# A change to a kernel

A Trainium2 kernel in raw Bass. Each change is traced through the code before it is run; then its result is given, and at the end why.

## The inputs

From the reference program:

~~~python
D_MODEL = 1024
BATCH = 1
SEQ = 512
DEPTH = 2
HEAD_DIM = 64
N_HEADS = 16
DIL_WINDOWS = (128, 512, 2048)
DIL_RATES = (1, 4, 16)
N_DIL = 3
N_KV_HEADS = 2
CMP_STRIDE = 16
CMP_LEN = 32
CMP_HIDDEN = 128
SEL_BLOCK = 64
N_SELECT = 16
SLIDE_WINDOW = 512
D_FF = 2816
Q_BLOCK = 128
ROPE_THETA = 10000.0
EPS = 1e-6
DEPTH_2 = 1
D_MIX = D_MODEL
D_LRU = D_MIX // 2
D_CONV = D_MIX - D_LRU
LRU_HEADS = 8
LRU_HEAD_DIM = D_LRU // LRU_HEADS
LRU_CONV_WIDTH = 4
LRU_C = 8.0
LRU_A_MIN = 0.9
LRU_A_MAX = 0.999
CONV_GROUPS = 8
CONV_GROUP_DIM = D_CONV // CONV_GROUPS
CONF_KERNEL = 31
PEER_HEADS = 8
PEER_N_KEYS = 128
PEER_N_EXPERTS = PEER_N_KEYS ** 2
PEER_D_QUERY = 256
PEER_HALF = PEER_D_QUERY // 2
PEER_TOPK = 16
PEER_BLOCK = 128
_drawn_inputs = setup_inputs
def setup_inputs(seed=0):
    out = dict(first_inputs(seed))
    for name, value in second_inputs(seed + 1).items():
        if name != "x":
            out[name + "_2"] = value
    return out
def setup_inputs(seed=0):
    import zlib
    import numpy as np
    out = dict(_drawn_inputs(seed))
    spreads = {}
    factors = {'a_q_gain': 6.881,
     'a_k_gain': 7.149,
     'kv_norm_g': 4.644,
     'kv_k_gain': 8.0,
     'b_q_gain': 8.0,
     'lru_b_rg_2': 36.591,
     'lru_b_ig_2': 7.661,
     'conf_norm_g_2': 13.964,
     'conf_norm_b_2': 15.289,
     'beta_lru_2': 17.473,
     'beta_conv_2': 18.682,
     'ffn_norm_g_2': 15.642,
     'final_norm_g_2': 8.694,
     'mix_norm_g_2': 2.744}
    for name, (base, spread) in spreads.items():
        noise = np.random.default_rng([zlib.crc32(name.encode()), seed]).standard_normal(out[name].shape)
        drawn = base * np.exp(spread * noise) if base else spread * noise
        out[name] = __import__('jax').numpy.asarray(drawn.astype(out[name].dtype))
    for name, factor in factors.items():
        out[name] = (out[name] * factor).astype(out[name].dtype)
    return out
~~~

## The kernel

This version passes the check below. Parts that the changes do not touch are left out, as marked.

~~~python
import concourse.bass as bass
import numpy as np
from concourse import mybir
from contextlib import ExitStack
F32 = mybir.dt.float32
F32R = mybir.dt.float32r
BF16 = mybir.dt.bfloat16
U32 = mybir.dt.uint32
ALU = mybir.AluOpType
ACT = mybir.ActivationFunctionType
AX = mybir.AxisListType
P = 128
T = 512
D = 1024
KT = D // P
DFF = 2816
FT = DFF // P
HD = 64
NH = 16
# ... lines 20 to 30 left out
COLS = dict(norm_g=48, b_ada=160, kv_g=8, mix_g=8, lconv_w=16, lconv_b=4, b_rg=8, b_ig=8, lam=8,
# ... lines 32 to 39 left out
def scratch(k, ctx, name, shape, dt=F32):
    k.made += 1
    return ctx.enter_context(k.nc.sbuf_tensor(f"{name}_{k.made}", shape, dt))
# ... lines 43 to 63 left out
def split_hi(k, i, c):
    if isinstance(i, int) and i * 2 + c >= N_SLABS:
        return
    k.nc.scalar.wait_ge(k.raw_in[c % 2], 16 * (i + c // 2 + 1))
    k.nc.scalar.wait_ge(k.slab_used, 2 * i + c + 1)
    k.nc.scalar.activation(k.whi[:, c % 2, :], k.raw[:, c % 2, :], ACT.Copy).then_inc(k.hi_in, 1)
def split_lo(k, i, c):
    if isinstance(i, int) and i * 2 + c >= N_SLABS:
        return
    nc = k.nc
    nc.vector.wait_ge(k.hi_in, 2 * i + c + 1)
    nc.vector.tensor_tensor(k.wlo[:, c % 2, :], k.raw[:, c % 2, :], k.whi[:, c % 2, :].bitcast(F32),
                            ALU.subtract).then_inc(k.raw_free, 1)
# ... lines 77 to 80 left out
def slab_ready(k, i, c):
    k.nc.tensor.wait_ge(k.raw_free, 2 * i + c + 3)
def mm3(k, out, slot, col, rhs_hi, rhs_lo, start, stop, m=P):
    mm = k.nc.tensor.matmul
    hi, lo = k.whi[:, slot, col:col + m], k.wlo[:, slot, col:col + m]
    mm(out, hi, rhs_hi, start=start, stop=False)
    mm(out, hi, rhs_lo, start=False, stop=False)
    return mm(out, lo, rhs_hi, start=False, stop=stop)
def mm3_moving(k, out, x_hi, x_lo, slot, col, n, start, stop):
    mm = k.nc.tensor.matmul
    hi, lo = k.whi[:, slot, col:col + n], k.wlo[:, slot, col:col + n]
    mm(out, x_hi, hi, start=start, stop=False)
    mm(out, x_hi, lo, start=False, stop=False)
    return mm(out, x_lo, hi, start=False, stop=stop)
# ... lines 95 to 97 left out
class Ada:
# ... lines 99 to 117 left out
    def credit(self, ve):
        ve.sem_inc(self.s["used"], self.ring)
    def add(self, i, m):
        k, ve = self.k, self.k.nc.vector
        ve.wait_ge(self.slot_in[m % self.ring], 16 * (4 * i + self.loaded + m // self.ring + 1))
        slot = self.slots[m % self.ring]
        ve.scalar_tensor_tensor(slot, slot, 1.0, self.c, ALU.mult, ALU.mult,
                                accum_out=k.mod[:, bass.ds(16 * i + m + 8 * self.base, 1)]).then_inc(self.s["used"], 1)
    def columns(self, i, half):
        k, ve = self.k, self.k.nc.vector
        ve.wait_ge(self.s["used"], 16 * i + 8 * half + 8 + self.ring)
        at = bass.ds(16 * i + 8 * (half + self.base), KT)
# ... lines 130 to 132 left out
    def gains(self, groups):
        k, ve = self.k, self.k.nc.vector
# ... lines 135 to 148 left out
        ins.then_inc(self.s["cols"], 1)
def stage_init(k, d):
    nc = k.nc
    with ExitStack() as ctx:
# ... lines 153 to 157 left out
        def _(sp):
            sp.dma_start(k.h[:], d["x"]).then_inc(const, 16)
            sp.dma_start(k.cols[:], d["cols"]).then_inc(par_in, 16)
            sp.dma_start(k.ident[:], d["ident"]).then_inc(const, 16)
            sp.wait_ge(const, 32)
            sp.sem_inc(k.n["h"], KT)
# ... lines 164 to 180 left out
        def _(pe):
            pe.sem_inc(k.slab_used, 2)
# ... lines 183 to 186 left out
        def _(ve):
            ve.sem_inc(k.raw_free, 2)
# ... lines 189 to 205 left out
SUM_BANK = 7
def norm_square(k, act, n, t, ring, total=None):
# ... lines 208 to 213 left out
    k.nc.scalar.activation(total if total is not None and n == 0 else ring[:, n % 2, :], k.h[:, t, :], ACT.Square)\
        .then_inc(k.n["sq"], 1)
def norm_add(k, ve, n, ring, total):
    ve.wait_ge(k.n["sq"], KT * k.norms + n + 1)
# ... lines 218 to 222 left out
        k.nc.tensor.matmul(bank(k, b), x, w, start=True, stop=True)
def norm_total(k, pe, total, rb=SUM_BANK):
# ... lines 225 to 229 left out
        last = k.nc.tensor.matmul(bank(k, SUM_BANK, 1, b), total[:, b * P:(b + 1) * P], k.ones[:, 0:1],
                                  start=b == 0, stop=b == NB - 1)
# ... lines 232 to 234 left out
def norm_sum(k, pe, n, ring):
    pe.wait_ge(k.n["sq"], KT * k.norms + n + 1)
    for b in range(NB):
        last = k.nc.tensor.matmul(bank(k, SUM_BANK, 1, b), ring[:, n % 2, b * P:(b + 1) * P], k.ones[:, 0:1],
                                  start=n == 0 and b == 0, stop=n == KT - 1 and b == NB - 1)
    last.then_inc(k.n["summed"], 1)
def norm_warm(k, act):
    k.nc.scalar.activation(k.r4[:, 2, 0:1], k.ident[:, 0:1], ACT.Sqrt)
def norm_std(k, act):
    act.wait_ge(k.n["summed"], KT * k.norms + KT)
    k.nc.scalar.activation(k.r4[:, 0, :], bank(k, SUM_BANK, NB), ACT.Sqrt, scale=1.0 / D, bias=k.eps[:, 0:1])\
# ... lines 246 to 250 left out
    V = k.nc.vector
    ve.wait_ge(k.n["std"], k.norms + 1)
    V.reciprocal(k.r4[:, 1, :], k.r4[:, 0, :]).then_inc(k.n["r4"], 1)
def norm_spread(k, pe, rb, norms):
    pe.wait_ge(k.n["r4"], norms)
    for b in range(NB):
# ... lines 257 to 299 stand in the diff
def mm3_tile_moving(k, pe, t, outs, slot, c, n):
    mm = k.nc.tensor.matmul
    pe.wait_ge(k.n["hi"], KT * k.heads + t + 1)
    for r, out in enumerate(outs):
        x = k.xh[:, t, r * P:(r + 1) * P]
        mm(out, x, k.whi[:, slot, c:c + n], start=t == 0, stop=False)
        mm(out, x, k.wlo[:, slot, c:c + n], start=False, stop=False)
    norm_tile(k, pe, t)
    for r, out in enumerate(outs):
        last = mm(out, k.xl[:, t, r * P:(r + 1) * P], k.whi[:, slot, c:c + n], start=False, stop=t == KT - 1)
    return last
def stage_ffn(k, name, norm, gate, d=None, ada_base=None):
# ... lines 312 to 316 left out
    with ExitStack() as ctx:
        hh = scratch(k, ctx, "hid_hi", [P, FT, T], F32R)
        hl = scratch(k, ctx, "hid_lo", [P, FT, T], F32R)
        sil = scratch(k, ctx, "silu", [P, 2, T], F32)
# ... lines 321 to 344 left out
        def _(act):
            def up(i, c, it):
                act.wait_ge(k.slab_used, 2 * i + f + c + 3)
                act.wait_ge(hid_lo, 2 * i + c + 1)
                nc.scalar.activation(sil[:, c % 2, :], bank(k, c % 2), ACT.Silu).then_inc(silu_ready, 1)
                act.wait_ge(prod_ready, 2 * i + c + 3)
# ... lines 351 to 357 stand in the diff
            two_step(act, n_out - 1, lambda i, c: split_hi(k, i, c), f + n_in + 2)
            norm_warm(k, act)
            for n, m in enumerate(LAST):
                norm_square(k, act, n, m, sil, total)
            if f > 0:
                split_hi(k, 0, f + n_in + n_out + 1)
            norm_std(k, act)
        @blk.vector
        def _(ve):
            ve.sem_inc(prod_ready, 2)
            ve.sem_inc(hid_lo, 2)
            if ada:
                ada.credit(ve)
            def up(i, c, it):
# ... lines 372 to 376 left out
                nc.vector.tensor_tensor(sil[:, c % 2, :], sil[:, c % 2, :], bank(k, 2 + c % 2),
                                        ALU.mult).then_inc(prod_ready, 1)
                ve.wait_ge(hid_hi, 2 * i + c + 1)
                nc.vector.tensor_tensor(hl[:, bass.ds(2 * i + c, 1), :], sil[:, c % 2:c % 2 + 1, :],
                                        hh[:, bass.ds(2 * i + c, 1), :].bitcast(F32), ALU.subtract).then_inc(hid_lo, 1)
# ... lines 382 to 388 stand in the diff
            if ada:
                ada.gains(6)
            two_step(ve, n_out - 1, lambda i, c: split_lo(k, i, c), f + n_in + 2)
            if ada:
                ve.wait_ge(ada.s["cols"], 1)
            for n, m in enumerate(LAST):
                if n < KT - 1:
                    ve.wait_ge(y_ready, n + 1)
                else:
                    ve.wait_ge(k.slab_used, f + n_in + n_out + 2)
                nc.vector.scalar_tensor_tensor(k.h[:, m, :], bank(k, m), gate[:, m:m + 1], k.h[:, m, :],
                                               ALU.mult, ALU.add).then_inc(k.n["h"], 1)
                if n > 1:
                    norm_add(k, ve, n - 1, sil, total)
            norm_add(k, ve, KT - 1, sil, total)
            norm_rinv(k, ve)
            if name in ("ffn01", "ffn11"):
                split_lo(k, 0, f + n_in + n_out + 1)
        @blk.tensor
        def _(pe):
            def up(i, c, it, first=False):
                slab_ready(k, i, f + c)
                pe.wait_ge(prod_ready, 2 * i + c + 1)
                for kt in range(KT if first else 0):
                    last = mm3_tile(k, pe, kt, [bank(k, c % 2), bank(k, 2 + c % 2)], (f + c) % 2,
                                    [kt * 256, kt * 256 + P])
                for half in range(0 if first else 2):
                    for kt in range(KT):
# ... lines 417 to 427 stand in the diff
                    up(3 * i + 3, c, i + 1)
            for c in range(18, n_in):
                up(0, c, None)
            def down(i, c, first=False, last_one=False):
                slab_ready(k, i, f + n_in + c)
                for n, m in enumerate((4, 5, 6, 7, 0, 1, 2, 3) if first else LAST if last_one else range(KT)):
# ... lines 434 to 444 left out
                    if last_one:
                        last.then_inc(y_ready if n < KT - 1 else k.slab_used, 1)
                if last_one:
                    norm_total(k, pe, total)
                else:
                    last.then_inc(k.slab_used, 1)
# ... lines 451 to 455 left out
def bank(k, b, n=T, at=0):
    return k.ps[:, b * T + at:b * T + at + n]
def heads(ap, n=8):
# ... lines 459 to 465 left out
def stage_project_dilated(k, d, hf, norm, qkT, vt, vw, mask):
    nc = k.nc
    f = FIRST["qkv"] + 18 * hf
    with ExitStack() as ctx:
        def sb(name, shape, dt=F32):
            return scratch(k, ctx, name, shape, dt)
        sq, a, b = (sb("dp_" + n, [P, T]) for n in ("sq", "a", "b"))
# ... lines 473 to 480 left out
        def wait_proj(eng, g, c, r):
            if r < NB - 1:
                eng.wait_ge(s["proj"], 9 * g + 3 * c + r + 1)
            else:
                eng.wait_ge(k.slab_used, 6 * g + f + 2 * c + 1 + 3)
# ... lines 486 to 496 left out
        def _(gp):
            gp.wait_ge(s["freed"], 16)
# ... lines 499 to 505 left out
        def _(pe):
            pe.sem_inc(s["tr"], 4)
            def group(g, first=False):
                for c in range(3):
                    for part in range(2):
                        slab_ready(k, 3 * g, f + 2 * c + part)
                        early = first and c == 0 and part == 0
                        for q in range(4 if early else 0):
                            if q == 0:
                                pe.wait_ge(s["freed"], 12 * g + NB)
                            last = mm3_tile_moving(k, pe, q, [bank(k, r) for r in range(NB)], f % 2, q * T, T)
                        for r in range(NB):
                            if part == 0 and not early:
                                pe.wait_ge(s["freed"], 12 * g + 4 * c + r + 1)
# ... lines 520 to 528 left out
                        last.then_inc(k.slab_used, 1)
                        if part == 0 and c > 0:
                            for r in range(NB):
                                n = 8 * g + 4 * (c - 1) + r
                                pe.wait_ge(s["rot"], n + 1)
                                pe.wait_ge(s["trc"], n + 1)
# ... lines 535 to 547 left out
        def _(act):
            act.sem_inc(s["trc"], 4)
            def group(g, first=False):
                for c in range(3):
                    if not (first and c == 0):
                        split_hi(k, 3 * g, f + 2 * c + 1)
                    if c > 0:
                        for r in range(NB):
                            act.wait_ge(s["tr"], 8 * g + 4 * (c - 1) + r + 5)
                            dst = qkT[:, c - 1, bass.ds(g, 1), :, r * P:(r + 1) * P].rearrange("p a h m -> p (a h) m")
                            nc.scalar.activation(dst, heads(bank(k, 4 + r), 4), ACT.Copy).then_inc(s["trc"], 1)
                    split_hi(k, 3 * g, f + 2 * c + 2)
                    for r in range(NB if c < 2 else 0):
                        n = 8 * g + 4 * c + r
                        wait_proj(act, g, c, r)
                        nc.scalar.activation(sq[:], bank(k, r), ACT.Square).then_inc(s["sq"], 1)
# ... lines 564 to 574 left out
        def _(ve):
            V = nc.vector
            ve.sem_inc(s["freed"], 4)
            def group(g, first=False):
                for c in range(3):
                    if not (first and c == 0):
                        split_lo(k, 3 * g, f + 2 * c + 1)
                    if c == 2:
                        split_lo(k, 3 * g, f + 2 * c + 2)
                        for r in range(NB):
                            wait_proj(ve, g, c, r)
                            V.tensor_copy(vt[:, bass.ds(g, 1), r, :].rearrange("p a n -> p (a n)"),
                                          bank(k, r)).then_inc(s["freed"], 1)
                        continue
                    gain = gains[:, bass.ds(g + 3 * c, 1), :]
# ... lines 590 to 592 left out
                    V.tensor_tensor(tab[:, :, 1, 32:64], rope[:, :, 1, 32:64],
                                    gain[:, :, 0:32].to_broadcast([P, NB, 32]), ALU.mult).then_inc(s["tab"], 1)
                    split_lo(k, 3 * g, f + 2 * c + 2)
                    ve.wait_ge(s["tab"], 2 * g + c + 1)
                    for r in range(NB + 1):
                        n = 8 * g + 4 * c + r
                        if r < NB:
                            ve.wait_ge(s["sq"], n + 1)
                            V.tensor_reduce(ss[:], heads(sq[:]), AX.X, ALU.add).then_inc(s["chain"], 1)
                            ve.wait_ge(s["chain"], 2 * n + 1)
                            V.tensor_scalar(ss[:], ss[:], 1.0 / HD, EPS, ALU.mult, ALU.add).then_inc(s["var"], 1)
                        if r > 0:
                            before = heads(t[:, (r - 1) % 2, :])
                            ve.wait_ge(s["freed"], 12 * g + 4 * c + r + 4)
                            V.tensor_tensor(heads(a[:]), before, over_heads(tab[:, r - 1, 0, :]), ALU.mult)
                        if r < NB:
# ... lines 609 to 611 left out
                            V.tensor_tensor(heads(t[:, r % 2, :]), heads(bank(k, r)), rinv[:].unsqueeze(2).to_broadcast([P, 8, HD]),
                                            ALU.mult).then_inc(s["freed"], 1)
# ... lines 614 to 633 left out
def stage_attend_dilated(k, d, hf, qkT, vt, vw, mask):
    nc = k.nc
    U = 4 * NB
    with ExitStack() as ctx:
# ... lines 638 to 662 left out
        def _(pe):
# ... lines 664 to 680 left out
            def turn(u, h2):
                v = 2 * u + h2
                pe.wait_ge(s["scaled"], v + 1)
# ... lines 684 to 757 left out
        def _(ve):
# ... lines 759 to 769 left out
            def scaled(u, h2):
                v = 2 * u + h2
                ve.wait_ge(s["exp"], v + 1)
                V.reciprocal(w[:, u % 3, h2:h2 + 1], den[:, u % 3, h2:h2 + 1]).then_inc(s["w"], 1)
                ve.wait_ge(s["w"], v + 1)
                V.tensor_scalar(sm[:, u % 3, h2, :], sm[:, u % 3, h2, :], w[:, u % 3, h2:h2 + 1], None, ALU.mult)\
                    .then_inc(s["scaled"], 1)
# ... lines 777 to 794 left out
def stage_out_projection(k, name, gate, permuted=False, attention=True, saved=False, lru=None, rb=SUM_BANK):
    nc = k.nc
    f = FIRST[name]
    with ExitStack() as ctx:
# ... lines 799 to 813 left out
        def _(pe):
# ... lines 815 to 818 left out
            if lru is not None:
                slab_ready(k, 0, f)
                for kt in (4, 5, 6, 7, 0, 1, 2, 3):
                    if kt < 4:
                        pe.wait_ge(s["lo"], kt + 1)
                    for half in range(2):
                        last = mm3(k, out(half), f % 2, kt * 256 + half * P, k.xh[:, kt, :], k.xl[:, kt, :],
                                   kt == 4, kt == 3)
                        if kt == 3:
                            last.then_inc(k.slab_used if half else s["y"], 1)
            for c in range(0 if lru is None else 1, 4):
                slab_ready(k, 0, f + c)
                for half in range(2):
                    m = 2 * c + half
                    if attention and m == 0:
                        pe.wait_ge(s["lo"], KT)
# ... lines 835 to 837 left out
                    last.then_inc(k.slab_used if half else s["y"], 1)
            norm_total(k, pe, total, rb)
        @blk.scalar
        def _(act):
            for kt in range(KT if attention else 0):
                act.wait_ge(s["tr"], kt + 1)
                nc.scalar.activation(k.xh[:, kt, :], bank(k, kt), ACT.Copy).then_inc(s["hi"], 1)
            for kt in range(0 if lru is None else 4):
                act.wait_ge(s["scaled"], kt + 1)
                nc.scalar.activation(k.xh[:, kt, :], lru[:, kt, :], ACT.Copy).then_inc(s["hi"], 1)
# ... lines 848 to 857 left out
        def _(ve):
            for kt in range(KT if attention else 0):
                ve.wait_ge(s["hi"], kt + 1)
                nc.vector.tensor_tensor(k.xl[:, kt, :], bank(k, kt), k.xh[:, kt, :].bitcast(F32), ALU.subtract)\
                    .then_inc(s["lo"], 1)
            def low(kt):
                ve.wait_ge(s["hi"], kt + 1)
                nc.vector.tensor_tensor(k.xl[:, kt, :], lru[:, kt, :], k.xh[:, kt, :].bitcast(F32), ALU.subtract)\
                    .then_inc(s["lo"], 1)
            for kt in range(0 if lru is None else 4):
                nc.vector.scalar_tensor_tensor(lru[:, kt, :], lru[:, kt, :], col(k, "beta_l", kt), bank(k, LRU_SPREAD),
                                               ALU.mult, ALU.mult).then_inc(s["scaled"], 1)
# ... lines 870 to 873 left out
            for c in range(4):
                split_lo(k, 0, f + 1 + c)
                for half in range(2):
                    m = 2 * c + half
                    ve.wait_ge(*((k.slab_used, f + c + 3) if half else (s["y"], c + 1)))
# ... lines 879 to 891 left out
                    elif half == 0 and c == 1:
# ... lines 893 to 896 left out
            split_lo(k, 0, f + 5)
    k.norms += 1
def stage_dilated(k, d, norm, gate):
    nc = k.nc
    with ExitStack() as ctx:
        qkT = scratch(k, ctx, "qkT", [P, 2, 3, 4, T], F32)
        v = scratch(k, ctx, "v_tok", [P, 2 + 3 * NB, T], F32)
        vt = v[:, 2:, :].rearrange("p (g r) n -> p g r n", g=3)
        vw = v[:, 0:6, :].rearrange("p (w j) n -> p w j n", w=3)
        mask = scratch(k, ctx, "mask_dil", [P, NB, T], F32)
        for hf in range(2):
# ... lines 908 to 914 stand in the diff
    with ExitStack() as ctx:
        def sb(name, shape, dt=F32):
            return scratch(k, ctx, name, shape, dt)
        w1, w2 = sb("phi1", [P, 2, 16, P]), sb("phi2", [P, 2, HD])
        pos = sb("cmp_pos", [P, 2, 32])
        ct = sb("cmp_t", [P, 2, T])
        win = sb("cmp_win", [P, 2, 16, 2, NC])
        hid = sb("cmp_hid", [P, 4, NC])
        rope, gains = sb("kv_rope", [P, NB, 2, HD]), sb("kv_gains", [P, 3, HD])
        sq, t, a, b, rot = (sb("kv_" + n, [P, NB, 2, HD]) for n in ("sq", "t", "a", "b", "rot"))
        st = sb("kv_st", [P, 2, 8])
        kT, vn = sb("nsa_kT", [HD, 2, 2, T]), sb("nsa_v", [P, 2, NB, P])
        kcT, vc = sb("nsa_kcT", [HD, 2, 31]), sb("nsa_vc", [31, 2, HD])
        s = signals(k, ctx, "kv_", ("const", "ct", "hid", "sq", "std", "kt", "win", "red", "var", "rinv", "tn", "gn", "mul", "rot",
              "freed", "ph1", "tr", "ph2", "trc", "kc", "vc", "kept"))
# ... lines 930 to 936 stand in the diff
                             (rope[:], d["rope_nat"]), (gains[:], d["gains"][:, 7:10, :])):
                sp.dma_start(dst, src).then_inc(s["const"], 16)
            for c in range(3):
                load_slab(k, sp, 0, f + 2 + c)
            sp.wait_ge(s["freed"], 2)
            sp.dma_start(k.kv_dram["vn"], vn[:]).then_inc(s["kept"], 16)
            sp.wait_ge(s["kt"], 4)
            sp.dma_start(k.kv_dram["kT"], kT[:]).then_inc(s["kept"], 16)
            sp.wait_ge(s["vc"], 1)
            sp.dma_start(k.kv_dram["vc"], vc[:]).then_inc(s["kept"], 16)
# ... lines 947 to 955 stand in the diff
            last.then_inc(k.slab_used, 1)
            for c in (1, 2):
                slab_ready(k, 0, f + c)
                if c == 2:
                    pe.wait_ge(s["freed"], 1)
                for r in range(NB):
                    for kt in range(KT):
                        last = mm3_moving(k, k.ps[:, r * T:r * T + 256], k.xh[:, kt, r * P:(r + 1) * P],
                                          k.xl[:, kt, r * P:(r + 1) * P], (f + c) % 2, kt * 256, 256,
                                          kt == 0, kt == KT - 1)
                last.then_inc(k.slab_used, 1)
                if c == 1:
                    pe.wait_ge(s["const"], 80)
                    pe.wait_ge(s["win"], 1)
                    for i in range(2):
                        for l in range(16):
                            last = nc.tensor.matmul(bank(k, 6, 2 * NC, i * 64), w1[:, i, l, :],
# ... lines 973 to 978 left out
                for h in range(2):
                    for r in range(NB):
                        last = nc.tensor.transpose(k.ps[0:HD, (4 + h) * T + r * P:(4 + h) * T + (r + 1) * P],
                                                   rot[:, r, h, :], k.ident[:])
                last.then_inc(s["tr"], 1)
# ... lines 984 to 997 stand in the diff
            act.wait_ge(k.slab_used, f + 3)
            nc.scalar.activation(ct[:], k.ps[:, 4 * T:6 * T].rearrange("p (i t) -> p i t", i=2),
                                 ACT.Copy).then_inc(s["ct"], 1)
            split_hi(k, 0, f + 2)
            for c in (1, 2):
                act.wait_ge(k.slab_used, f + c + 3)
                nc.scalar.activation(sq[:].rearrange("p r h d -> p r (h d)"), tok(0, P), ACT.Square)\
# ... lines 1005 to 1010 stand in the diff
                        nc.scalar.activation(hid[:, 2 * i:2 * i + 2, :].rearrange("p h c -> p (h c)"),
                                             bank(k, 6, 2 * NC, i * 64), ACT.Silu).then_inc(s["hid"], 1)
                act.wait_ge(s["tr"], c)
                for h in range(2):
                    nc.scalar.activation(kT[:, c - 1, h, :], k.ps[0:HD, (4 + h) * T:(5 + h) * T], ACT.Copy)\
# ... lines 1016 to 1029 stand in the diff
            norm_low(k, ve, ct, mod[0], mod[1], SUM_BANK)
            ve.wait_ge(s["const"], 80)
            ve.wait_ge(s["ct"], 1)
            blocks = ct[:].rearrange("p i (c l) -> p i l c", l=16)
            for i in range(2):
                for part in range(2):
                    for odd in range(2):
                        for h in range(2):
                            src = slice(HD * h, HD * h + HD)
                            last = V.tensor_tensor(win[HD * odd:HD * odd + HD, i, 8 * part:8 * part + 8, h, :],
                                                   blocks[src, i, odd::2, part:part + NC],
                                                   pos[src, i, 16 * part + odd:16 * part + 16:2].unsqueeze(2)
                                                   .to_broadcast([HD, 8, NC]), ALU.add)
            last.then_inc(s["win"], 1)
            split_lo(k, 0, f + 2)
            def norm(c, rows, squares, source, dest, stat, gain):
                ve.wait_ge(s["sq"], c)
# ... lines 1047 to 1057 left out
                V.tensor_tensor(dest.rearrange("p r h d -> p (r h) d") if len(dest.shape) == 4 else dest,
                                dest.rearrange("p r h d -> p (r h) d") if len(dest.shape) == 4 else dest,
                                gain, ALU.mult).then_inc(s["gn"], 1)
            for c in (1, 2):
                norm(c, P, sq[:].rearrange("p r h d -> p (r h) d"),
                     tok(0, P).rearrange("p r (h d) -> p r h d", h=2), t[:], (st[:, 0, :], st[:, 1, :]),
                     over_heads(gains[:, c, :]))
                V.tensor_copy(vn[:, c - 1, :, :], tok(P, P)).then_inc(s["freed"], 1)
                ve.wait_ge(s["gn"], c)
                both = lambda ap: ap.unsqueeze(2).to_broadcast([P, NB, 2, ap.shape[2]])
                V.tensor_tensor(a[:], t[:], both(rope[:, :, 0, :]), ALU.mult)
                V.tensor_tensor(b[:, :, :, 0:32], t[:, :, :, 32:64], both(rope[:, :, 1, 0:32]), ALU.mult)
                V.tensor_tensor(b[:, :, :, 32:64], t[:, :, :, 0:32], both(rope[:, :, 1, 32:64]), ALU.mult)\
                    .then_inc(s["mul"], 1)
                ve.wait_ge(s["mul"], c)
                if c == 2:
                    ve.wait_ge(s["tr"], 1)
# ... lines 1075 to 1084 stand in the diff
def stage_project_nsa(k, d, norm, qT, gates, rs, kk, kc, vz, vcb, qs, causal, mcmp):
    nc = k.nc
    f = FIRST["wq"]
    with ExitStack() as ctx:
        def sb(name, shape, dt=F32):
            return scratch(k, ctx, name, shape, dt)
        sq, a, b = (sb("nq_" + n, [P, T]) for n in ("sq", "a", "b"))
# ... lines 1092 to 1099 left out
        s = signals(k, ctx, "nq_", ("zero", "keys", "keys_hi", "keys_lo", "const", "proj", "sq", "red", "var", "std", "freed", "mul",
              "q", "q0", "tr", "trc", "tab", "wgh", "wgl", "gates", "gT", "gtr", "gcopy", "kept", "masks", "qhi0", "qhi"))
        blk = ctx.enter_context(nc.Block(no_gpsimd_drain=True))
        def wait_proj(eng, c, r):
            eng.wait_ge(*((s["proj"], 3 * c + r + 1) if r < 3 else (k.slab_used, f + 2 * c + 4)))
        @blk.sync
        def _(sp):
# ... lines 1107 to 1118 left out
            for h in range(2):
                sp.dma_start(vcb[32 * h:32 * h + 31, :, HD * h:HD * h + HD], k.kv_dram["vc"]).then_inc(s["kept"], 16)
# ... lines 1121 to 1129 left out
        def _(gp):
# ... lines 1131 to 1134 left out
            gp.wait_ge(s["trc"], 8)
# ... lines 1136 to 1140 left out
        def _(pe):
            def transposes(c):
                for r in range(NB):
                    pe.wait_ge(s["q0"], 4 * c + r + 1)
                    for i in range(2):
# ... lines 1146 to 1148 left out
                        if n >= 4:
                            pe.wait_ge(s["trc"], n - 3)
# ... lines 1151 to 1155 left out
            for c in range(2):
                for part in range(2):
# ... lines 1158 to 1161 left out
                    for r in range(NB):
                        if part == 0 and c == 1:
                            pe.wait_ge(s["freed"], r + 1)
# ... lines 1165 to 1174 left out
                    last.then_inc(k.slab_used, 1)
# ... lines 1176 to 1192 left out
        def _(act):
            def copies(first, last):
                for n in range(first, last):
                    c, (r, i) = n // 8, divmod(n % 8, 2)
                    act.wait_ge(s["tr"], n + 1)
                    nc.scalar.activation(qT[:, i, 4 * c:4 * c + 4, r * P:(r + 1) * P], heads(bank(k, 4 + n % 4), 4),
                                         ACT.Copy, scale=1.0 if i else gain_row[:, 0:1]).then_inc(s["trc"], 1)
# ... lines 1200 to 1202 left out
            for c in range(2):
                if c == 1:
                    act.wait_ge(s["gates"], 1)
                    act.wait_ge(s["tab"], 1)
                    nc.scalar.activation(gT, k.ps[0:48, 4 * T:5 * T], ACT.Sigmoid).then_inc(s["gT"], 1)
# ... lines 1208 to 1213 left out
                    act.wait_ge(s["trc"], 8)
# ... lines 1215 to 1220 left out
                for r in range(NB):
# ... lines 1222 to 1230 left out
                    nc.scalar.activation(sq[:], bank(k, r), ACT.Square).then_inc(s["sq"], 1)
# ... lines 1232 to 1237 left out
        def _(ve):
# ... lines 1239 to 1246 left out
            for c in range(2):
# ... lines 1248 to 1256 left out
                for r in range(NB):
                    n = 4 * c + r
                    raw = heads(bank(k, r))
                    ve.wait_ge(s["sq"], n + 1)
                    V.tensor_reduce(ss[:, r, 8 * c:8 * c + 8], heads(sq[:]), AX.X, ALU.add).then_inc(s["red"], 1)
# ... lines 1262 to 1265 left out
                    rope_mul(V, raw, heads(a[:]), heads(b[:]), tab[:, r, 0, :], tab[:, r, 1, :]).then_inc(s["mul"], 1)
                    ve.wait_ge(s["mul"], n + 1)
                    ve.sem_inc(s["freed"], 1)
# ... lines 1269 to 1279 left out
def stage_attend_nsa(k, d, qT, gates, rs, kk, kc, vz, vcb, qs, causal, mcmp):
    nc = k.nc
    NC, G, PAIRS = 32, 2 * NH, NH // 2
    with ExitStack() as ctx:
# ... lines 1284 to 1324 left out
        def _(pe):
# ... lines 1326 to 1353 left out
            def turn(g, c):
                if c == 0:
                    pe.wait_ge(s["scaled"], g + 1)
# ... lines 1357 to 1388 left out
            for g in range(-4, G + 1):
                ahead, now, turned = g + 4 < G, 0 <= g < G, 0 <= g + 1 < G
# ... lines 1391 to 1418 left out
        def _(act):
# ... lines 1420 to 1440 left out
            def copy_c(p):
# ... lines 1442 to 1445 left out
                A(ptc[:, p % 2, :], k.ps[0:2 * NC, (2 + n % 4) * T:(3 + n % 4) * T], ACT.Copy).then_inc(s["copied"], 1)
# ... lines 1447 to 1469 left out
        def _(ve):
# ... lines 1471 to 1544 left out
            for g in range(-4, G):
                scaling, ahead, compressed = 0 <= g + 2 < G, g + 4 < G, g % 4 == 3 and g + 1 < G
# ... lines 1547 to 1599 left out
    V = k.nc.vector
# ... lines 1601 to 1609 left out
    V = k.nc.vector
# ... lines 1611 to 1629 left out
    V = k.nc.vector
# ... lines 1631 to 1633 left out
    for n, (tap, to, at, size) in enumerate(((0, 2, 0, T - 2), (1, 1, 0, T - 1), (3, 0, 1, T - 1))):
# ... lines 1635 to 1737 left out
def stage_branches(k, z, y, glu, acc, diag, xc, wgt, gones, rows, sel, ls, mx):
    nc = k.nc
    with ExitStack() as ctx:
# ... lines 1741 to 1879 left out
        def _(ve):
# ... lines 1881 to 1909 left out
            def scaled(t):
                ve.wait_ge(s["spc"], 1)
                V.scalar_tensor_tensor(y[:, 4 + t, :], y[:, 4 + t, :], col(k, "beta_c", t), bank(k, CONV_SPREAD),
                                       ALU.mult, ALU.mult).then_inc(s["scaled"], 1)
# ... lines 1914 to 1972 left out
AT_V = 8 + N_U
# ... lines 1974 to 1994 left out
def stage_peer(k, d, norm, out):
# ... lines 1996 to 1998 left out
    PAIRS = 4 * 16 + 12 * 4
    with ExitStack() as ctx:
# ... lines 2001 to 2032 left out
        with ExitStack() as part:
# ... lines 2034 to 2038 left out
            sq, ot, gain = sb("px_sq", [P, D]), sb("px_o", [P, 2, D]), sb("px_gain", [P, D])
# ... lines 2040 to 2060 left out
        def value_steps(eng, body, between=None):
# ... lines 2062 to 2179 left out
        def keys_of(pe, h, j, i, n, between=None):
# ... lines 2181 to 2197 left out
        def values(pe, h, j, first=False, final=False):
            pe.wait_ge(s["lo"], 4 * h + 2 * j + 2)
            slab_ready(k, h, f + AT_V + j)
            slot = (f + AT_V + j) % 2
            for r in ((2, 0, 1) if first else range(NBD)):
# ... lines 2203 to 2205 left out
                for dh in range(2):
                    for half in range(2):
                        at = half * D + dh * T
                        hi, lo = gh[:, j % 2, half, tok], gl[:, j % 2, half, tok]
# ... lines 2210 to 2218 left out
        def _(pe):
# ... lines 2220 to 2246 left out
            def last_step(n):
                def between(half):
# ... lines 2249 to 2268 left out
        def _(act):
# ... lines 2270 to 2304 left out
            def his(h, j):
                for half in range(2):
# ... lines 2307 to 2309 left out
                    A(gh[:, j % 2, half, :], pd[:, half, :], ACT.Copy).then_inc(s["hi"], 1)
            norm_high(k, act, norm_ring, norm[1])
            query_copy(0, 0, f)
            act.sem_inc(s["g"], 4)
# ... lines 2314 to 2338 left out
            act.sem_inc(s["act_a"], 1)
# ... lines 2340 to 2384 left out
            for n, r in enumerate(ORDER):
                act.wait_ge(s["sum"], n + 1)
                A(sq[:], h_tok[:, r, :], ACT.Square, accum_out=fin[:, 0, r:r + 1]).then_inc(s["sq"], 1)
# ... lines 2388 to 2390 left out
        def _(ve):
# ... lines 2392 to 2397 left out
            tiles = [(r, h) for r in range(NB) for h in range(2)]
# ... lines 2399 to 2482 left out
            def products(h, j):
                V.wait_ge(a_in[j % 2], 16 * h + 16 * (j // 2) + 16)
                for half in range(2):
                    if half == 0 and not (isinstance(h, int) and 2 * h + j < 1):
                        V.wait_ge(s["lo"], 4 * h + 2 * j)
# ... lines 2488 to 2507 left out
            def lows(h, j):
                for half in range(2):
                    V.wait_ge(s["hi"], 4 * h + 2 * j + half + 1)
                    V.tensor_tensor(gl[:, j % 2, half, :], pd[:, half, :], gh[:, j % 2, half, :].bitcast(F32),
                                    ALU.subtract).then_inc(s["lo"], 1)
            ve.sem_inc(s["ch"], 2 * STEPS)
# ... lines 2514 to 2534 left out
            ve.sem_inc(s["chained"], 1)
# ... lines 2536 to 2594 left out
            def add(n):
# ... lines 2596 to 2601 left out
                V.tensor_tensor(h_tok[:, r, :], h_tok[:, r, :], k.ps[:, 2 * r * T:2 * (r + 1) * T], ALU.add).then_inc(s["sum"], 1)
            def finish(n):
                r = ORDER[n]
                ve.wait_ge(s["sq"], n + 1)
# ... lines 2606 to 2613 left out
            ve.wait_ge(s["gain"], 16)
# ... lines 2615 to 2671 left out
def build(nc, d, out):
# ... lines 2673 to 2675 left out
    with ExitStack() as ctx:
        def sb(name, shape, dt=F32):
            return ctx.enter_context(nc.sbuf_tensor(name, shape, dt))
        k.cols = sb("cols", [P, N_COLS])
        k.mod = sb("mod", [P, COLS["b_ada"]])
        k.gain = sb("gain", [P, 56])
        k.gate = sb("gate", [P, 48])
        k.ident = sb("ident", [P, P])
# ... lines 2684 to 2693 left out
        k.ps = ctx.enter_context(nc.psum_tensor("ps", [P, 8 * T], F32))
# ... lines 2695 to 2701 left out
        k.slab_used = ctx.enter_context(nc.semaphore("slab_used"))
        k.norms = k.heads = 0
        k.n = {n: ctx.enter_context(nc.semaphore("norm_" + n)) for n in
               ("h", "sq", "summed", "std", "r4", "r", "scaled", "hi", "lo")}
        k.w_dram = d["slabs"]
        k.h_dram = nc.dram_tensor("h_dram", [P, KT * T], F32).ap()
        k.kv_dram = {n: nc.dram_tensor(f"{n}_dram", shape, F32).ap() for n, shape in (
            ("kT", [HD, 2, 2, T]), ("vn", [P, 2, NB, P]), ("kcT", [HD, 2, 31]), ("vc", [31, 2, HD]))}
# ... lines 2710 to 2712 left out
        def ga(l, s):
            return k.gain[:, 24 * l + 8 * s:24 * l + 8 * s + 8], k.mod[:, shift_of(l, s):shift_of(l, s) + 8]
        def gt(l, s):
            return k.gate[:, 24 * l + 8 * s:24 * l + 8 * s + 8]
        stages = [
            lambda: stage_init(k, d),
# ... lines 2719 to 2725 stand in the diff
            lambda: stage_mixer(k, d, (col(k, "mix_g", 0, 8), None)),
            lambda: stage_peer(k, d, (col(k, "ffn_g", 0, 8), None), out),
        ]
        for stage in stages:
            stage()
def layouts(np, x, c, norm_g, w_ada, b_ada, ffn_w_in, ffn_w_out, a_w_qkv, a_q_gain, a_k_gain, a_w_o, kv_norm_g,
# ... lines 2732 to 2736 left out
    def tiles(v):
# ... lines 2738 to 2745 left out
    def put(name, a, at=0):
# ... lines 2747 to 2767 left out
    cols = dict(norm_g=tiles(norm_g), b_ada=np.concatenate(
# ... lines 2769 to 2774 left out
    a = dict(
        x=np.asarray(x, f)[0].T.reshape(KT, P, T).transpose(1, 0, 2),
        cols=np.concatenate([cols[n] for n in COLS], 1),
        ident=np.eye(P, dtype=f), c_rows=np.broadcast_to(np.asarray(c, f), (P, D)), w_ada=np.concatenate(ada, 0), slabs=slabs,
# ... lines 2779 to 2792 left out
~~~

## The check

Each version is built for the chip and then run in the instruction-level simulator with its race detector on. The run must end, and the outputs must be finite and agree with the reference within bounds. A version can fail by a data race, a semaphore race, a deadlock, NaN or inf, wrong values, a read of memory that it has not written, or a refusal by the build. The simulator fills memory that was never written with NaN and refuses most reads of bytes that still belong to an earlier tile.

## Change 1, to the kernel above

~~~diff
--- before.py
+++ after.py
@@ -257,43 +257,45 @@
         last = k.nc.tensor.matmul(bank(k, rb, P, b * P), k.r4[:, 1, b:b + 1].to_broadcast([P, P]), k.ident[:],
                                   start=True, stop=True)
     last.then_inc(k.n["r"], 1)
-def norm_high(k, act, stage, shift, between=None):
-    for t in range(KT):
-        act.wait_ge(k.n["scaled"], KT * k.heads + t + 1)
+def norm_high(k, act, stage, shift, between=None, tiles=range(KT), ahead=0):
+    for t in tiles:
+        at = KT * (k.heads + ahead) + t + 1
+        act.wait_ge(k.n["scaled"], at)
         k.nc.scalar.activation(k.xh[:, t, :], stage[:, t % 2, :], ACT.Identity,
                                bias=0.0 if shift is None else shift[:, t:t + 1]).then_inc(k.n["hi"], 1)
         if t == 2 and between:
             between()
-def norm_low(k, ve, stage, gain, shift, rb, permuted=False, between=None):
+def norm_low(k, ve, stage, gain, shift, rb, permuted=False, between=None, tiles=range(KT), ahead=0):
     V = k.nc.vector
-    ve.wait_ge(k.n["r"], k.heads + 1)
+    done = KT * (k.heads + ahead)
+    ve.wait_ge(k.n["r"], k.heads + ahead + 1)
     def scaled(t):
         if t > 1:
-            ve.wait_ge(k.n["lo"], KT * k.heads + t - 1)
+            ve.wait_ge(k.n["lo"], done + t - 1)
         src, r, dst = k.h[:, t, :], bank(k, rb), stage[:, t % 2, :]
         if permuted:
             src = src.rearrange("p (m r) -> p r m", r=4)
             r = r.rearrange("p (m r) -> p r m", r=4)
             dst = dst.rearrange("p (r m) -> p r m", r=4)
         V.scalar_tensor_tensor(dst, src, gain[:, t:t + 1], r, ALU.mult, ALU.mult).then_inc(k.n["scaled"], 1)
-    scaled(0)
-    for t in range(KT):
-        if t + 1 < KT:
+    scaled(tiles[0])
+    for t in tiles:
+        if t + 1 in tiles:
             scaled(t + 1)
-        ve.wait_ge(k.n["hi"], KT * k.heads + t + 1)
+        ve.wait_ge(k.n["hi"], done + t + 1)
         V.scalar_tensor_tensor(k.xl[:, t, :], stage[:, t % 2, :], 0.0 if shift is None else shift[:, t:t + 1],
                                k.xh[:, t, :].bitcast(F32), ALU.add, ALU.subtract).then_inc(k.n["lo"], 1)
         if t == 4 and between:
             between()
-def norm_tile(k, pe, t):
-    pe.wait_ge(k.n["lo"], KT * k.heads + t + 1)
-def mm3_tile(k, pe, t, outs, slot, cols):
+def norm_tile(k, pe, t, ahead=0):
+    pe.wait_ge(k.n["lo"], KT * (k.heads + ahead) + t + 1)
+def mm3_tile(k, pe, t, outs, slot, cols, ahead=0):
     mm = k.nc.tensor.matmul
-    pe.wait_ge(k.n["hi"], KT * k.heads + t + 1)
+    pe.wait_ge(k.n["hi"], KT * (k.heads + ahead) + t + 1)
     for out, c in zip(outs, cols):
         mm(out, k.whi[:, slot, c:c + P], k.xh[:, t, :], start=t == 0, stop=False)
         mm(out, k.wlo[:, slot, c:c + P], k.xh[:, t, :], start=False, stop=False)
-    norm_tile(k, pe, t)
+    norm_tile(k, pe, t, ahead)
     for out, c in zip(outs, cols):
         last = mm(out, k.whi[:, slot, c:c + P], k.xl[:, t, :], start=False, stop=t == KT - 1)
     return last
@@ -351,7 +353,8 @@
                 nc.scalar.activation(hh[:, bass.ds(2 * i + c, 1), :], sil[:, c % 2:c % 2 + 1, :],
                                      ACT.Copy).then_inc(hid_hi, 1)
                 split_hi(k, i, f + c + 2)
-            norm_high(k, act, sil, norm[1], None if f > 0 else lambda: split_hi(k, 0, f + 1))
+            if name != "ffn10":
+                norm_high(k, act, sil, norm[1], None if f > 0 else lambda: split_hi(k, 0, f + 1))
             if ada:
                 ada.silu_c(act)
             up_steps(act, up)
@@ -382,7 +385,8 @@
                 if making and c % 3 == 2:
                     ada.columns(it, c // 3)
                 split_lo(k, i, f + c + 2)
-            norm_low(k, ve, sil, norm[0], norm[1], SUM_BANK, between=None if f > 0 else lambda: split_lo(k, 0, f + 1))
+            if name != "ffn10":
+                norm_low(k, ve, sil, norm[0], norm[1], SUM_BANK, between=None if f > 0 else lambda: split_lo(k, 0, f + 1))
             if ada:
                 ve.wait_ge(ada.s["c"], 1)
             up_steps(ve, up)
@@ -417,11 +421,11 @@
                         last = mm3(k, bank(k, 2 * half + c % 2), (f + c) % 2, kt * 256 + half * P, k.xh[:, kt, :],
                                    k.xl[:, kt, :], kt == 0, kt == KT - 1)
                 last.then_inc(k.slab_used, 1)
-            if f == 0 or name == "ffn10":
+            if f == 0:
                 norm_spread(k, pe, SUM_BANK, k.norms)
-            else:
+            elif name != "ffn10":
                 norm_start(k, pe, f)
-            for c in range(6):
+            for c in range(1 if name == "ffn10" else 0, 6):
                 up(0, c, 0, c == 0)
             with pe.Fori(0, 2) as i:
                 for c in range(6):
@@ -908,7 +912,7 @@
             stage_project_dilated(k, d, hf, norm, qkT, vt, vw, mask)
             stage_attend_dilated(k, d, hf, qkT, vt, vw, mask)
     stage_out_projection(k, "awo", gate, permuted=True, attention=False, saved=True)
-def stage_shared_kv(k, d, mod):
+def stage_shared_kv(k, d, mod, coming):
     nc = k.nc
     f = FIRST["wkv"]
     NC = 31
@@ -930,7 +934,8 @@
         blk = ctx.enter_context(nc.Block(no_gpsimd_drain=True))
         def tok(c0, n):
             return k.ps[:].rearrange("p (b n) -> p b n", b=8)[:, 0:NB, c0:c0 + n]
-        k2 = k.ps[0:NC, 7 * T:7 * T + 2 * HD].rearrange("p (h d) -> p h d", h=2)
+        K2 = 6 * T + 2 * P
+        k2 = k.ps[0:NC, K2:K2 + 2 * HD].rearrange("p (h d) -> p h d", h=2)
         @blk.sync
         def _(sp):
             for dst, src in ((w1[:], d["phi_w1"]), (w2[:], d["phi_w2"]), (pos[:], d["cmp_pos"]),
@@ -947,9 +952,16 @@
             sp.wait_ge(s["kc"], 1)
             sp.dma_start(k.kv_dram["kcT"], kcT[:]).then_inc(s["kept"], 16)
             sp.wait_ge(s["kept"], 64)
+        def turn_keys():
+            nc.tensor.wait_ge(s["gn"], 3)
+            for h in range(2):
+                last = nc.tensor.transpose(k.ps[0:HD, 6 * T + h * 32:6 * T + h * 32 + NC], t[0:NC, 0, h, :],
+                                           k.ident[0:NC, 0:NC])
+            last.then_inc(s["trc"], 1)
         @blk.tensor
         def _(pe):
             norm_start(k, pe, f)
+            pe.sem_inc(k.n["r"], 1)
             slab_ready(k, 0, f)
             for kt in range(KT):
                 last = mm3_tile(k, pe, kt, [bank(k, 4), bank(k, 5)], f % 2, [kt * 256, kt * 256 + P])
@@ -984,14 +996,16 @@
             pe.wait_ge(s["hid"], 2)
             for h in range(2):
                 for i in range(2):
-                    last = nc.tensor.matmul(k.ps[0:NC, 7 * T + (2 * i + h) * HD:7 * T + (2 * i + h + 1) * HD],
+                    last = nc.tensor.matmul(k.ps[0:NC, K2 + (2 * i + h) * HD:K2 + (2 * i + h + 1) * HD],
                                             hid[:, 2 * i + h, :], w2[:, i, :], start=True, stop=True)
             last.then_inc(s["ph2"], 1)
-            pe.wait_ge(s["gn"], 3)
-            for h in range(2):
-                last = nc.tensor.transpose(k.ps[0:HD, 6 * T + h * 32:6 * T + h * 32 + NC], t[0:NC, 0, h, :],
-                                           k.ident[0:NC, 0:NC])
-            last.then_inc(s["trc"], 1)
+            pe.wait_ge(s["freed"], 2)
+            slab_ready(k, 0, f + 3)
+            for kt in range(KT):
+                if kt == 4:
+                    turn_keys()
+                last = mm3_tile(k, pe, kt, [bank(k, 0), bank(k, 2)], (f + 3) % 2, [kt * 256, kt * 256 + P], ahead=1)
+            last.then_inc(k.slab_used, 1)
         @blk.scalar
         def _(act):
             norm_high(k, act, ct, mod[1])
@@ -1005,6 +1019,9 @@
                     .then_inc(s["sq"], 1)
                 act.wait_ge(s["var"], c)
                 nc.scalar.activation(st[:, 0, :], st[:, 0, :], ACT.Sqrt).then_inc(s["std"], 1)
+                if c == 2:
+                    split_hi(k, 0, f + 4)
+                    norm_high(k, act, ct, coming[1], tiles=range(0, 2), ahead=1)
                 if c == 1:
                     act.wait_ge(s["ph1"], 1)
                     for i in range(2):
@@ -1016,14 +1033,16 @@
                         .then_inc(s["kt"], 1)
                 if c == 1:
                     split_hi(k, 0, f + 3)
-            split_hi(k, 0, f + 4)
+            norm_high(k, act, ct, coming[1], tiles=range(2, 3), ahead=1)
             act.wait_ge(s["ph2"], 1)
             nc.scalar.activation(sq[0:NC, 0], k2, ACT.Square).then_inc(s["sq"], 1)
             act.wait_ge(s["var"], 3)
             nc.scalar.activation(st[0:NC, 0, 0:2], st[0:NC, 0, 0:2], ACT.Sqrt).then_inc(s["std"], 1)
+            norm_high(k, act, ct, coming[1], tiles=range(3, 6), ahead=1)
             act.wait_ge(s["trc"], 1)
             nc.scalar.activation(kcT[:], k.ps[0:HD, 6 * T:6 * T + 64].rearrange("p (h c) -> p h c", h=2)[:, :, 0:NC],
                                  ACT.Copy).then_inc(s["kc"], 1)
+            norm_high(k, act, ct, coming[1], tiles=range(6, KT), ahead=1)
         @blk.vector
         def _(ve):
             V = nc.vector
@@ -1075,10 +1094,14 @@
                 V.tensor_tensor(rot[:], a[:], b[:], ALU.add).then_inc(s["rot"], 1)
                 if c == 1:
                     split_lo(k, 0, f + 3)
+            norm_low(k, ve, ct, coming[0], coming[1], SUM_BANK, tiles=range(0, 3), ahead=1)
+            ve.wait_ge(s["ph2"], 1)
+            V.tensor_copy(vc[:].rearrange("p h d -> p (h d)"), k.ps[0:NC, K2 + P:K2 + 2 * P]).then_inc(s["vc"], 1)
             norm(3, NC, sq[0:NC, 0], k2, t[0:NC, 0], (st[0:NC, 0, 0:2], st[0:NC, 1, 0:2]),
                  gains[0:NC, 0, :].unsqueeze(1).to_broadcast([NC, 2, HD]))
-            V.tensor_copy(vc[:].rearrange("p h d -> p (h d)"), k.ps[0:NC, 7 * T + P:7 * T + 2 * P]).then_inc(s["vc"], 1)
+            norm_low(k, ve, ct, coming[0], coming[1], SUM_BANK, tiles=range(3, 6), ahead=1)
             split_lo(k, 0, f + 4)
+            norm_low(k, ve, ct, coming[0], coming[1], SUM_BANK, tiles=range(6, KT), ahead=1)
     k.heads += 1
 def own_rows(h):
     return slice(HD * (h % 2), HD * (h % 2) + HD), slice(HD - HD * (h % 2), P - HD * (h % 2))
@@ -2719,7 +2742,7 @@
             lambda: stage_ffn(k, "ffn00", ga(0, 0), gt(0, 0), d, 2),
             lambda: stage_dilated(k, d, ga(0, 1), gt(0, 1)),
             lambda: stage_ffn(k, "ffn01", ga(0, 2), gt(0, 2), d, 8),
-            lambda: stage_shared_kv(k, d, (k.gain[:, 48:56], k.mod[:, 72:80])),
+            lambda: stage_shared_kv(k, d, (k.gain[:, 48:56], k.mod[:, 72:80]), ga(1, 0)),
             lambda: stage_ffn(k, "ffn10", ga(1, 0), gt(1, 0), d, 14),
             lambda: stage_nsa(k, d, ga(1, 1), gt(1, 1)),
             lambda: stage_ffn(k, "ffn11", ga(1, 2), gt(1, 2)),
~~~

### Trace

1. The diff, hunk by hunk.
   - `norm_high`, `norm_low`, `norm_tile` and `mm3_tile` gain `ahead`; the first two also gain `tiles`. Semaphores: r, scaled, hi, lo.
   - `stage_ffn` "ffn10" drops `norm_high`, `norm_low`, the spread and `up(0, 0)`.
   - `stage_shared_kv` gains `coming`. `k2` and the `vc` half move from bank 7 to bank 6, columns 256 to 511.
   - `turn_keys` is factored out; PE gains `pe.sem_inc(k.n["r"], 1)` and a slab f+3 matmul into banks 0 and 2.
   - ACT moves `split_hi(f + 4)` earlier and gains `norm_high` pieces 0–1, 2, 3–5, 6–7.
   - DVE gains `norm_low` pieces 0–2, 3–5, 6–7, and the `vc` copy moves ahead of `norm(3, ...)`.
   - `build` passes `ga(1, 0)`.

2. Do the pieces of `norm_low` equal one loop? With done = 8(heads+1), piece 0–2 runs scaled 0, scaled 1, xl 0, scaled 2 (waits lo done+1), xl 1, xl 2. `if t + 1 in tiles` stops scaled 3. Piece 3–5 opens with scaled 3 after lo done+2, which frees `ct` slot 1 from tile 1. Piece 6–7 opens with scaled 6 after lo done+5, freeing slot 0 from tile 4. ACT's read of each slot is finished because xl t waits hi done+t+1 first. The stage adds 16 to scaled, hi and lo in all; the previous two stages added 8 each, so later counts agree.

3. Can r be met by the wrong increment? A PE `sem_inc` on its own does not signal matmul completion; the Trainium skill's PSUM page warns of that for sequencer instructions. `norm_start` and the end of `norm_total` are left out. `norm_total` takes `rb` although its sums name `SUM_BANK` directly, which fits a spread issued in the preceding block, but that body is unprinted. If the spread's increment belongs to the preceding block, the first `wait r >= heads + 1` is already met, and the added increment serves only `heads + 2`. The printed lines show no conflict. The reciprocal broadcast itself is read first in the ordinary `norm_low`, whose wait is unchanged.

4. Does bank 7 still hold the broadcast when the second norm reads it? Every printed bank-7 writer in this stage, `k2` and the `vc` half, now uses `K2 = 6*T + 2*P`. Four blocks of 64 columns fill 256–511 exactly. Bank 7 is therefore kept, and h is not altered by this stage, so r matches.

5. Is bank 6 shared safely? phi1 uses columns 0–61 and 64–125; `pe.wait_ge(s["hid"], 2)` precedes phi2, so both ACT reads are complete. The transposes use 0–30 and 32–62. They wait gn 3, which follows DVE's `vc` copy and its `k2` reads, and through var 3 follows ACT's Square. `start=True` clears bits but leaves finished data, and each phi2 product is one matmul. PE's writes do not meet the readers.

6. Do the two readers of bank 6 meet? DVE now does `ve.wait_ge(s["ph2"], 1)` and reads columns 384–511; ACT does `act.wait_ge(s["ph2"], 1)` and squares columns 256–383. Before, the copy came after `norm(3)`, hence after sq 3. That wait is gone from the copy. DVE has waited hi done+3, so ACT has finished tile 2, but Square is not ordered against the copy. The PSUM page says ScalarE reads against VectorE reads on one bank and quadrant collide on the chip, and both are on partitions 0–30. No byte is written, so there is no data hazard in the usual sense. In time, ph2 needs only rot 2, the last transposes and four small matmuls, while the two engines pass three 512-wide tiles before it. ACT then starts Square right after tile 2, whereas DVE still runs xl 2 over 512 columns first. Overlap is unlikely, though not excluded by a wait. This remains open as the one risk.

7. Are `xh` and `xl` free when overwritten? ACT in trip c=2 waited slab_used f+5. With the initial 2, that means slabs up to f+2 are consumed, so all moving reads of both arrays by PE are done. DVE's xl 0 follows hi done+1, hence also follows it. `ct` was last read by the win build; DVE wrote it back only after sq 2, far past win 1, which PE consumed before the phi1 matmuls.

8. Are slabs and banks right for the early matmul? `slab_ready(k, 0, f + 3)` asks raw_free f+6: initial 2 plus f+4 splits, and `split_lo(f + 3)` runs at c=1. Banks 0 and 2 were read by Square and norm 2 and then the `vn` copy; `freed` 2 follows all of these. Columns `kt*256` and `+P` match `up` in ffn10 with c=0, whose outputs are banks 0 and 2. The stage's three loads end at f+4, so both slabs needed are present. FIRST is unprinted, but the old ffn10 required its first two slabs split here, consistent with f+3 and f+4.

9. Is `split_hi(f + 4)` too early? It waits slab_used f+5, so slab f+2, the former holder of the same slot, is finished. `split_lo(f + 4)` waits hi_in f+5 and precedes tiles 6–7, which have no need of that slab.

10. Is there a cycle? ACT stops for scaled 0 and 1 before waiting tr 2. DVE reaches those after rot 2, which needs std 2 (already sent) and tr 1, so it does not need kt from trip 2. PE sends tr 2, then ph2, then starts tiles 0–3. Tile 3 needs lo done+4, which DVE gives after `norm(3)`; that needs sq 3 and std 3, which ACT sends before its piece 3–5. At kt=4, gn 3 is past, so trc follows. ACT waits trc after hi done+6, hence DVE is not held; then the last piece runs. The chain terminates.

11. ffn10 without its head: slab_used has f10+3 on entry, so ACT's `up(0, 0)` Silu proceeds on bank 0 and DVE multiplies with bank 2. PE starts at c=1 on banks 1 and 3. xl is complete because PE waited lo done+8 in the previous stage. `ga(1, 0)` was already read by the old ffn10 before its own `ada.gains`, so it is ready earlier; whether it is ready one stage sooner follows since shared_kv makes no ada columns in its printed lines.

12. Operands: ACT Identity with a column bias, DVE `scalar_tensor_tensor` with one PSUM input, and matmul outputs each within one bank are forms already in use. No buffer is added.

13. Forecast: counts, banks and order close. The riskiest access is the `vc` copy beside Square in bank 6: read against read, only timing separates them, so a bank conflict is the main way to fail. Bank 7's reuse is closed by `K2`, and banks 0 and 2 by `pe.wait_ge(s["freed"], 2)`. A pass is more likely.

Verdict before the run: it passes the check (chance of passing: 69 in 100).

### Result

The version failed with a data race.

~~~text
PsumBankConflict: PSUM bank conflict (core 0): DVE READ(ps) and the earlier Activation READ(ps) both use PSUM bank 6, partitions 0-31, and nothing orders them: the earlier instruction is Activation instruction #569 and engine DVE is only synchronized with Activation instructions through #568.
Prior Instruction I-9960 : ACT Activation wait:S[kv_ph2]>=1 out=[dt.float32@kv_sq_55_set:[[512, 31], [1, 128]]] in=[dt.float32@ps_set+3328:[[4096, 31], [1, 128]], 0, 1, 0] func=ActivationFunctionType.Square  update:S[kv_sq]++1
Current Instruction I-10077 : DVE TensorCopy wait:S[kv_ph2]>=1 out=[dt.float32@nsa_vc_64_set:[[128, 31], [1, 128]]] in=[dt.float32@ps_set+3456:[[4096, 31], [1, 128]]]  update:S[kv_vc]++1
~~~

## Trying a fix

Step 6 found it: the `vc` copy (I-10077, column 384) and the Square of `k2` (I-9960, column 256) both read bank 6 after only `kv_ph2` 1. The copy needs `sq` 3, before `norm(3, ...)` raises `gn` 3 and releases PE's transposes.

~~~diff
--- before.py
+++ after.py
@@ -1096,5 +1096,5 @@
                     split_lo(k, 0, f + 3)
             norm_low(k, ve, ct, coming[0], coming[1], SUM_BANK, tiles=range(0, 3), ahead=1)
-            ve.wait_ge(s["ph2"], 1)
+            ve.wait_ge(s["sq"], 3)
             V.tensor_copy(vc[:].rearrange("p h d -> p (h d)"), k.ps[0:NC, K2 + P:K2 + 2 * P]).then_inc(s["vc"], 1)
             norm(3, NC, sq[0:NC, 0], k2, t[0:NC, 0], (st[0:NC, 0, 0:2], st[0:NC, 1, 0:2]),
~~~

The third `sq` increment comes from the Square itself, which waits `ph2`, so the copy follows both the matmuls and ACT's read. ACT needs only `scaled` up to tile 2 to get there, and DVE has sent that, so no cycle arises. PE's transposes still wait `gn` 3, behind the copy. No count or buffer changes. What remains is a fault hidden later, in the r counts or in ffn10 without its head. Chance of passing: 83 in 100.

The patched version passed the check.

The run confirms that the `sq` 3 wait orders the two bank 6 reads and that nothing else fails this check; the patched version was not run on a chip. It cures the fault. It gives up the overlap of the copy with Square; `norm(3, ...)` opens with the same wait anyway. The forecast's "ACT needs only `scaled` up to tile 2" is too narrow: ACT also waits for `tr` 2 and `ph2`. The run did not deadlock, so neither of them depends on the copy.

## Why change 1 failed

A wait on the producer does not order its two consumers. The Trainium skill's PSUM page states that a ScalarE read at the same time as a VectorE read in one bank and quadrant, disjoint columns included, raises `PSUM_COLLISION` and mostly returns wrong data. Before the change, the copy followed `norm(3, ...)`, whose `ve.wait_ge(s["sq"], c)` covered it. A run on the chip would be harmed if the two reads overlapped in time.

The trace in hindsight. Step 6 found the exact pair, the lost `sq` 3 order and the PSUM rule, and kept it open as a risk, but discounted it: "No byte is written, so there is no data hazard in the usual sense" and "Overlap is unlikely, though not excluded by a wait". The check counts a PSUM bank conflict between accesses that nothing orders as a data race, and estimated durations order nothing. Step 13 repeated the error: "only timing separates them" is already the failure, not a risk beside a pass.

Step 5's "PE's writes do not meet the readers" is true; it covers PE against the readers, and reader against reader was left to step 6. The pass of the patched version bears it out.

Steps 10 and 12 do not bear on the fault. Step 13's "counts, banks and order close" is false for this pair, whose order does not close.

To carry over. When a change moves a PSUM read ahead of a wait, list the other engines' accesses, reads included, to that bank and quadrant, and require that something other than timing orders each pair, such as semaphore waits, directly or through a chain.
